# A change to a kernel

A Trainium2 kernel in Tile. Each change is traced through the code before it is run; then its result is given, and at the end why.

## The inputs

From the reference program:

~~~python
D_MODEL = 1024
BATCH = 1
SEQ = 256
DEPTH = 1
GLA_HEADS = 4
GLA_DK = 128
GLA_DV = 256
GLA_RANK = 16
GLA_TAU = 16.0
GLA_CHUNK = 64
GLA_QK = GLA_HEADS * GLA_DK
GLA_V = GLA_HEADS * GLA_DV
SGU_GROUPS = 8
SGU_CH = D_MODEL // SGU_GROUPS
SGU_W = SGU_GROUPS * SGU_CH
SGU_CHUNK = 128
PEER_HEADS = 8
PEER_NKEYS = 128
PEER_NEXP = PEER_NKEYS * PEER_NKEYS
PEER_DQ = 256
PEER_TOPK = 16
PEER_BLOCK = 128
EPS = 1e-6
IN_SIZES = (GLA_QK, GLA_QK, GLA_V, GLA_V, GLA_RANK, SGU_W, SGU_W, D_MODEL, D_MODEL)
IN_WIDTH = sum(IN_SIZES)
IN_SPLITS = [int(s) for s in np.cumsum(IN_SIZES)[:-1]]
DEPTH_2 = 2
GRID_W = 64
CTX_LEN = 256
ROPE_THETA = 10000.0
Q_BLOCK = 128
MLA_HEADS = 4
MLA_Q_RANK = 256
MLA_KV_RANK = 128
MLA_NOPE = 64
MLA_ROPE = 32
MLA_V = 64
DIFF_HEADS = 4
DIFF_QK = 32
DIFF_V = 2 * DIFF_QK
GQA_HEADS = 8
GQA_KV_HEADS = 2
GQA_DIM = 64
GQA_GROUP = GQA_HEADS // GQA_KV_HEADS
MIX_WIDTH = MLA_HEADS * MLA_V + DIFF_HEADS * DIFF_V + GQA_HEADS * GQA_DIM
def setup_inputs(seed=0):
    out = dict(first_inputs(seed))
    for name, value in second_inputs(seed + 1).items():
        if name != "x":
            out[name + "_2"] = value
    return out
def setup_inputs(seed=0):
    import zlib
    import numpy as np
    out = dict(_drawn_inputs(seed))
    spreads = {}
    factors = {'b_ada': 4.124,
     'norm1_w': 8.0,
     'w_alpha_up': 2.741,
     'b_alpha': 8.0,
     'gla_norm_w': 8.0,
     'sgu_ln_w': 8.0,
     'sgu_ln_b': 8.0,
     'sgu_b': 8.0,
     'norm2_w': 8.0,
     'peer_w_q': 8.0,
     'peer_keys1': 8.0,
     'peer_keys2': 8.0,
     'peer_down': 8.0,
     'peer_up': 8.0,
     'final_norm_w': 2.899,
     'g_attn_pre_2': 2.919,
     'g_mla_q_2': 8.0,
     'g_mla_kv_2': 6.572,
     'lambda_q2_2': 4.18,
     'lambda_k2_2': 7.059,
     'g_diff_sub_2': 24.616,
     'g_gqa_q_2': 8.0,
     'g_gqa_k_2': 8.0,
     'g_ffn_post_2': 2.893,
     'g_attn_post_2': 4.615,
     'lambda_q1_2': 8.0,
     'lambda_k1_2': 8.0}
    for name, (base, spread) in spreads.items():
        noise = np.random.default_rng([zlib.crc32(name.encode()), seed]).standard_normal(out[name].shape)
        drawn = base * np.exp(spread * noise) if base else spread * noise
        out[name] = __import__('jax').numpy.asarray(drawn.astype(out[name].dtype))
    for name, factor in factors.items():
        out[name] = (out[name] * factor).astype(out[name].dtype)
    return out
~~~

## The kernel

This version passes the check below. Parts that the changes do not touch are left out, as marked.

~~~python
import math
from contextlib import ExitStack, nullcontext
import numpy as np
import concourse.bass as bass
import concourse.tile as tile
from concourse import mybir
from concourse._compat import with_exitstack
F32 = mybir.dt.float32
F32R = mybir.dt.float32r
I32 = mybir.dt.int32
BF16 = mybir.dt.bfloat16
U32 = mybir.dt.uint32
# ... lines 13 to 16 left out
P = 128
T = 256
D = 1024
KD = 8
EPS = 1e-6
FFN = 2816
U = 1024
# ... lines 24 to 29 left out
CST = {}
# ... lines 31 to 36 left out
_layout(COLS, [("b_ada", 48), ("norm1", 8), ("norm2", 8), ("b_ada2", 96),
# ... lines 38 to 42 left out
_layout(CST, [("ident", 128), ("tri", 128), ("iota", 16),
              ("cs", 64), ("ss", 64), ("cl", 128), ("sl", 128)])
def drain(g):
    for _ in g:
        pass
def merge(*gens):
    live = [[0.0, i, g] for i, g in enumerate(gens)]
    while live:
        e = min(live)
        try:
            e[0] += next(e[2])
        except StopIteration:
            live.remove(e)
def together(*gens):
    live = [[0.0, i, g] for i, g in enumerate(gens)]
    now = 0.0
    while live:
# ... lines 60 to 63 left out
        try:
            e[0] += next(e[2])
        except StopIteration:
            live.remove(e)
def beside(main, side):
    now, at = 0.0, 0.0
    for y in main:
        now += y
        while at < now:
            z = next(side, None)
            if z is None:
# ... lines 75 to 77 left out
def slow(g, f):
    for y in g:
        yield y * f
def chain(*gens):
    for g in gens:
        yield from g
class Kern:
# ... lines 85 to 90 stand in the diff
        if self.dbg is not None and name in self.dbg:
            self.nc.sync.dma_start(out=self.dbg[name], in_=ap)
    def dump2(self, name, ts):
        if self.dbg is not None and name in self.dbg:
            for t in range(2):
                self.nc.sync.dma_start(out=self.dbg[name][:, t, :], in_=ts[t])
    def pool(self, ctx, name, bufs=1, **kw):
        p = ctx.enter_context(self.tc.tile_pool(name=name, bufs=bufs, **kw))
        if DBG_POOLS is not None:
            DBG_POOLS.append((name, p))
        return p
    def setup(self):
        nc, a = self.nc, self.a
        self.per = self.pool(self.ctx, "per")
        self.small = self.pool(self.ctx, "small", 4)
        self.raw = self.pool(self.ctx, "raw", 4)
        self.rowp = self.pool(self.ctx, "rowp", 2)
        self.ps = self.pool(self.ctx, "ps", 4, space=PSUM)
        self.acc = self.pool(self.ctx, "acc", 4, space=PSUM)
        per = self.per
        self.xt = per.tile([P, 2, D], F32, name="xt")
        self.cvec = per.tile([P, KD, 3], F32, name="cvec")
        self.cst = per.tile([P, CST["_n"]], F32, name="cst")
        self.cols = per.tile([P, COLS["_n"]], F32, name="cols")
        nc.sync.dma_start(out=self.cvec, in_=a["cvec"])
        for t in range(2):
            nc.sync.dma_start(out=self.xt[:, t, :], in_=a["x"][t * P:(t + 1) * P, :])
        nc.scalar.dma_start(out=self.cst, in_=a["cst"])
        nc.scalar.dma_start(out=self.cols, in_=a["cols"])
        self.ident = self.c("ident")
        self.iota = per.tile([P, 16], OHT, name="iota")
# ... lines 122 to 128 stand in the diff
        nc.scalar.activation(th, self.cvec, AF.Tanh, scale=0.5)
        nc.vector.scalar_tensor_tensor(self.sil, th, 1.0, self.cvec, op0=ALU.add, op1=ALU.mult)
        self.lhs1 = per.tile([P, KD, 32], F32, name="lhs1")
        self.lhs2 = per.tile([P, KD, 32], F32, name="lhs2")
        nc.vector.memset(self.lhs1, 0.0)
        nc.vector.memset(self.lhs2, 0.0)
        nc.vector.tensor_scalar(self.lhs1[:, :, 0:1], self.sil[:, :, 0:1], 0.5, None, op0=ALU.mult)
        nc.vector.tensor_scalar(self.lhs2[:, :, 0:2], self.sil[:, :, 1:3], 0.5, None, op0=ALU.mult)
        self.mod1 = per.tile([P, 1, 48], F32, name="mod1")
        self.mod2 = [per.tile([P, 2, 48], F32, name=f"mod2_{l}") for l in range(2)]
    def c(self, name):
        o, n = CST[name]
        return self.cst[:, o:o + n]
    def col(self, name, i=0, n=None):
        o, m = COLS[name]
        return self.cols[:, o + i:o + i + (m if n is None else n)]
# ... lines 145 to 147 left out
    def load(self, src, n=U):
        t = self.raw.tile([P, U], F32, tag="raw", name="raw")
        self.nc.sync.dma_start(out=t[:, :n], in_=src)
        return t
    def weight(self, src, n, split):
        nc = self.nc
        raw = self.load(src, n)
        if not split:
# ... lines 156 to 163 stand in the diff
        if len(x) == 1:
            return [(x[0], y[0])]
        return [(x[0], y[0]), (x[0], y[1]), (x[1], y[0])]
    @staticmethod
    def sl(op, f):
        return tuple(f(x) for x in op)
    def mm(self, out, prs, first, last):
        n = len(prs)
        for i, (l, r) in enumerate(prs):
            self.mm_last = self.nc.tensor.matmul(out, l, r, start=first and i == 0, stop=last and i == n - 1)
    def pst(self, shape, name="ps"):
        return self._ps(self.ps, shape, "ps", name)
    def _ps(self, pool, shape, tag, name):
# ... lines 177 to 180 left out
        for s in shape[1:]:
            n *= s
        v = t[:shape[0], :n]
        if len(shape) == 3:
            return v.rearrange("p (a b) -> p a b", a=shape[1])
        return v.rearrange("p (a b c) -> p a b c", a=shape[1], b=shape[2])
    def act_acc(self, name="acc"):
        return self.acc.tile([P, 512], F32, tag="acc", name=name)
    def ada_group(self, w, g, lhs, nv, mod, bias):
        nc = self.nc
        ps = self.pst([P, 512], "ada")
        for k in range(KD):
            for i in range(2):
                c0 = g * 2048 + i * U
                src = w[k * P:(k + 1) * P, c0:c0 + U]
                if self.adaraw is None:
                    raw = self.load(src)
                else:
                    raw = self.adaraw.tile([P, U], F32, tag="araw", name="araw", bufs=ARAW)
                    if self.held > 0:
                        self.held -= 1
                        nc.vector.tensor_copy(raw[:, 0:1], self.mod1[:, 0, 0:1])
                    nc.sync.dma_start(out=raw, in_=src)
                for q in range(2):
                    j = 2 * i + q
# ... lines 206 to 211 stand in the diff
        for c in range(4):
            nc.tensor.transpose(pt[:, c, :], s[:, c * 128:(c + 1) * 128], self.ident)
        for v in range(nv):
            nc.vector.tensor_tensor(
# ... lines 216 to 226 stand in the diff
                nc.sync.dma_start(out=raw, in_=w[k * P:(k + 1) * P, c0:c0 + U])
                s = self.sil[:, k, c:c + 1]
                if k == 0:
                    nc.vector.tensor_scalar(acc, raw, s, None, op0=ALU.mult)
# ... lines 231 to 242 stand in the diff
        if n <= POWN:
            nc.gpsimd.tensor_tensor(ss, ss, self.mhalf[:, :n], op=ALU.pow)
            return ss
        y = self.small.tile([P, 32], I32, tag="nwy", name="nwy", bufs=2)[:, :n]
        tt = self.small.tile([P, 32], F32, tag="nwt", name="nwt", bufs=2)[:, :n]
        nc.vector.tensor_scalar(y, ss.bitcast(I32), 1, None, op0=ALU.logical_shift_right)
        nc.vector.tensor_scalar(y, y, -1, 0x5F3759DF, op0=ALU.mult, op1=ALU.add)
        yf = y.bitcast(F32)
        for _ in range(3):
            nc.vector.tensor_mul(tt, yf, yf)
            nc.vector.scalar_tensor_tensor(tt, tt, -0.5, ss, op0=ALU.mult, op1=ALU.mult)
            nc.vector.scalar_tensor_tensor(yf, tt, 1.5, yf, op0=ALU.add, op1=ALU.mult)
        nc.vector.tensor_copy(ss, yf)
        return ss
# ... lines 257 to 263 stand in the diff
        for hf in range(2):
            ps = self.pst([P, 4, 128], "bc")
            for k in range(4):
                kk = hf * 4 + k
                nc.tensor.matmul(ps[:, k, :], colap[:, kk:kk + 1].to_broadcast([P, P]), self.ident,
                                 start=True, stop=True)
            nc.scalar.copy(row[:, hf * 512:(hf + 1) * 512], ps.rearrange("p a b -> p (a b)"))
        return row
    def operand(self, pool, shape, tag, split, bufs=None):
        kw = {} if bufs is None else {"bufs": bufs}
        if split:
            return (pool.tile(shape, F32R, tag=tag + "h", name=tag + "h", **kw),
                    pool.tile(shape, F32R, tag=tag + "l", name=tag + "l", **kw))
        return (pool.tile(shape, F32, tag=tag, name=tag, **kw),)
    def put(self, op, f, src, scale=1.0):
        nc = self.nc
        if scale == 1.0:
            nc.scalar.copy(f(op[0]), src)
        else:
            nc.scalar.activation(f(op[0]), src, AF.Copy, scale=scale)
        if len(op) == 2:
            if scale == 1.0:
                nc.vector.tensor_sub(f(op[1]), src, f(op[0]).bitcast(F32))
            else:
                nc.vector.scalar_tensor_tensor(f(op[1]), src, scale, f(op[0]).bitcast(F32),
                                               op0=ALU.mult, op1=ALU.subtract)
    def norm_T(self, x, s_col, b_col, op, name):
        nc = self.nc
        xn = []
        self.rs = []
        for t in range(2):
# ... lines 295 to 301 stand in the diff
            ps = self.pst([P, 2, T], "nT")
            for q in range(2):
                k = 2 * kp + q
                for t in range(2):
                    nc.tensor.transpose(ps[:, q, t * P:(t + 1) * P], xn[t][:, k * P:(k + 1) * P], self.ident)
            full = op[0][:, 2 * kp:2 * kp + 2, :]
            if len(op) == 2:
                full = self.scratch()[:, :2 * T].rearrange("p (q t) -> p q t", q=2)
            for q in range(2):
                k = 2 * kp + q
                if q == 0 and len(op) == 2:
                    nc.vector.tensor_scalar(full[:, q, :], ps[:, q, :], s_col[:, k:k + 1], b_col[:, k:k + 1],
                                            op0=ALU.mult, op1=ALU.add)
                else:
                    nc.scalar.activation(full[:, q, :], ps[:, q, :], AF.Identity,
                                         scale=s_col[:, k:k + 1], bias=b_col[:, k:k + 1])
# ... lines 318 to 320 left out
    def tok_T(self, xtok, op, scale=1.0):
        nc = self.nc
        for kp in range(4):
            ps = self.pst([P, 2, T], "tT")
            for q in range(2):
                k = 2 * kp + q
                for t in range(2):
                    nc.tensor.transpose(ps[:, q, t * P:(t + 1) * P], xtok(t)[:, k * P:(k + 1) * P], self.ident)
            self.put(op, lambda z: z[:, 2 * kp:2 * kp + 2, :], ps, scale)
            yield 0.6
    def urgent(self, on):
        return self.tc.high_priority(HPO) if on else nullcontext()
    def pinned(self, ins):
        return nullcontext() if ins is None else self.tc.issue_after(ins.ins)
    def tok_block(self, op, src, N, split, pool=None, tag=None, stagger=0, pin=None):
        pss = [self._ps(self.ps if pool is None else pool, [P, N], "ps" if tag is None else tag, f"blk{t}") for t in range(2)]
        nu = 4
        later = []
        for u in range(nu):
            w = self.weight(src[u], 2 * N, split)
# ... lines 341 to 347 left out
            with self.pinned(pin[1] if pin and u >= pin[0] else None):
                products(0)
                later.append(products)
                if u < nu - stagger:
                    later.pop()(1)
                elif u == nu - 1:
                    with self.pinned(self.mm_last if stagger else None):
# ... lines 355 to 357 left out
        self.blk = pss
    def block1(self):
        nc, a = self.nc, self.a
        with ExitStack() as cs:
            self.hilo = self.pool(cs, "hiloA", HILOA)
            A = self.pool(cs, "A", 17)
            self.scratch = lambda: A.tile([P, D], F32, tag="b4", name="scr")
            self.h2 = self.peer.tile([P, 2, D], F32, name="h2")
            drain(self.ada_group(a["w_ada"], 0, self.lhs1, 1, self.mod1, self.col("b_ada")))
            s1 = self.small.tile([P, 8], F32, tag="s1", name="s1", bufs=1)
            m = self.mod1[:, 0, :]
            nc.vector.scalar_tensor_tensor(s1, m[:, 8:16], 1.0, self.col("norm1"), op0=ALU.add, op1=ALU.mult)
            hT = self.operand(A, [P, KD, T], "hT", True, bufs=1)
            drain(self.norm_T(self.xt, s1, m[:, 0:8], hT, "n1"))
            ada = [self.ada_group(a["w_ada"], g, self.lhs1, 1, self.mod1, self.col("b_ada")) for g in (1, 2)]
            self.adaraw, self.held = A if ARAW else None, ARAW
            merge(self.proj1(A, hT), slow(chain(*ada, self.ada2_early()), ADA_SLOW))
            gate1 = self.bcast_row(self.scratch(), m[:, 16:24])
            self.s2 = self.small.tile([P, 8], F32, tag="s2", name="s2", bufs=1)
            nc.vector.scalar_tensor_tensor(self.s2, m[:, 32:40], 1.0, self.col("norm2"), op0=ALU.add, op1=ALU.mult)
            mT = self.operand(A, [P, KD, T], "hT", True, bufs=1)
            self.r2 = []
            def out():
# ... lines 381 to 384 left out
                for b in range(2):
                    yield from self.tok_block(mT, a["w1b"][12 + b], 512, True, self.acc, "acc", STAGA if b else 0)
                    ins = None
                    for t in range(2):
                        sl = slice(b * 512, (b + 1) * 512)
                        tmp = self.scratch()[:, :512]
                        with self.pinned(ins):
                            nc.vector.tensor_mul(tmp, self.blk[t], gate1[:, sl])
                            ins = nc.vector.tensor_add(self.xt[:, t, sl], self.xt[:, t, sl], tmp)
                        if b:
                            self.r2.append(self.tile_rstd(self.xt, t, "r2"))
            beside(out(), slow(self.ada2_rest, ADA_SLOW2))
            self.adaraw = None
            self.dump("xm", self.xt)
    def proj1(self, A, hT):
        nc, a = self.nc, self.a
        w1 = a["w1b"]
        split = True
# ... lines 403 to 421 left out
        ps = self.pst([P, T], "alr")
# ... lines 423 to 432 left out
        for t in range(2):
            pz = self.pst([P, 512], "z")
            nc.tensor.matmul(pz, aT[:, t * P:(t + 1) * P], w17, start=True, stop=True)
            az = self.scratch()[:, :512]
            nc.scalar.activation(az, pz, AF.Abs)
            nc.scalar.activation(az, az, AF.Exp, scale=-1.0)
            nc.scalar.activation(az, az, AF.Ln, bias=1.0)
# ... lines 440 to 447 left out
        for b in range(2):
            blk = yield from block(b)
            for t in range(2):
                nc.scalar.copy(v[t][:, b * 512:(b + 1) * 512], blk[t])
# ... lines 452 to 455 left out
        for hp in range(2):
            pg = self.pst([P, 2, T], "G")
# ... lines 458 to 466 left out
        for u in range(4):
            ps = self.pst([P, 2, T], "qk")
            for q in range(2):
                w = self.weight(a["w1a"][2 * u + q], U, split)
# ... lines 471 to 486 left out
        for b in range(2):
            blk = yield from block(2 + b)
            for t in range(2):
                th = self.scratch()[:, :512]
                nc.scalar.activation(th, blk[t], AF.Tanh, scale=0.5)
                nc.vector.scalar_tensor_tensor(silr[t][:, b * 512:(b + 1) * 512], th, 1.0, blk[t],
                                               op0=ALU.add, op1=ALU.mult)
# ... lines 494 to 500 left out
        for b in range(2):
            blk = yield from block(6 + b)
            for t in range(2):
                nc.scalar.activation(vg[t][:, b * 512:(b + 1) * 512], blk[t], AF.Gelu, accum_out=sm[:, t, b:b + 1])
        self.sgu(A, u_, vg, sm, lnw, lnb, sgum, osg)
        for b in range(2):
            blk = yield from block(8 + b)
            for t in range(2):
                th = self.scratch()[:, :512]
                nc.scalar.activation(th, blk[t], AF.Tanh, scale=0.5)
                sl = slice(b * 512, (b + 1) * 512)
                nc.vector.scalar_tensor_tensor(o[t][:, sl], th, 1.0, o[t][:, sl], op0=ALU.add, op1=ALU.mult)
# ... lines 513 to 522 left out
    def gla_core(self, A, qd, ki, kt, eG, v, o, msk):
# ... lines 524 to 538 left out
        for t in range(2):
# ... lines 540 to 543 left out
            for half in range(2):
# ... lines 545 to 551 left out
                if n < 3:
                    for hp in range(2):
                        pk = self.pst([P, 2, 256], "kv")
# ... lines 555 to 558 left out
                        for q in range(2):
# ... lines 560 to 562 left out
                            else:
                                g = eG[:, h, n * 64 + 63:n * 64 + 64]
                                nc.vector.scalar_tensor_tensor(S[:, h, :], S[:, h, :], g, pk[:, q, :],
                                                               op0=ALU.mult, op1=ALU.add)
            for i in range(2):
                nc.scalar.copy(o[t][:, i * 512:(i + 1) * 512], po[i])
    def gla_norm(self, A, o, glaw, silr):
        nc = self.nc
        self.dump2("o_raw", o)
        ss = self.small.tile([P, 2, 4], F32, tag="ssg", name="ssg", bufs=1)
        for t in range(2):
            for h in range(4):
                junk = self.rowp.tile([P, D], BF16, tag="junk", name="junk", bufs=1)
                nc.scalar.activation(junk[:, :256], o[t][:, h * 256:(h + 1) * 256], AF.Square,
                                     accum_out=ss[:, t, h:h + 1])
        self.rstd(ss.rearrange("p a b -> p (a b)"), 8, 256, "gla")
        nc.vector.tensor_scalar(ss, ss, 0.5, None, op0=ALU.mult)
        for t in range(2):
            for h in range(4):
                hs = slice(h * 256, (h + 1) * 256)
                nc.vector.scalar_tensor_tensor(o[t][:, hs], o[t][:, hs], ss[:, t, h:h + 1], glaw[:, hs],
# ... lines 584 to 586 left out
    def sgu(self, A, u_, vg, sm, lnw, lnb, sgum, osg):
# ... lines 588 to 592 left out
        for t in range(2):
            junk = self.rowp.tile([P, D], BF16, tag="junk", name="junk", bufs=1)
            nc.scalar.activation(junk, vg[t], AF.Square, bias=mu[:, t:t + 1], accum_out=vs[:, t:t + 1])
        self.rstd(vs, 2, D, "ln")
        for t in range(2):
            nc.vector.tensor_scalar(vg[t], vg[t], mu[:, t:t + 1], vs[:, t:t + 1], op0=ALU.add, op1=ALU.mult)
            nc.vector.tensor_mul(vg[t], vg[t], lnw)
            nc.vector.tensor_add(vg[t], vg[t], lnb)
        for gp in range(4):
            ps = self.pst([P, 2, 2, P], "sgu")
# ... lines 603 to 606 left out
            for q in range(2):
                g = 2 * gp + q
                for t in range(2):
                    nc.vector.scalar_tensor_tensor(osg[t][:, g * P:(g + 1) * P], ps[:, q, t, :], self.col("sgu_b", g, 1),
                                                   u_[t][:, g * P:(g + 1) * P], op0=ALU.add, op1=ALU.mult)
        self.dump2("o_sgu", osg)
    def queries(self, A, B):
        nc, a = self.nc, self.a
        hT = self.b2.tile([P, KD, T], F32R, tag="kdSxc", name="hT").bitcast(F32)
        b2 = self.mod1[:, 0, 24:32]
        first = [self.b2.tile([P, U], F32R, tag=f"kmTxc{x}", name="wq0").bitcast(F32) for x in "hl"]
        for f in range(2):
            nc.sync.dma_start(out=first[f], in_=a["w1a"][8 + f])
        banks = [[self._ps(self.acc, [P, 4, P], "acc", "h2r") for _ in range(2)] for _ in range(2)]
        for k in range(8):
            for i, c in enumerate((self.s2, b2)):
                nc.tensor.matmul(banks[k // 4][i][:, k % 4, :], c[:, k:k + 1].to_broadcast([P, P]), self.ident,
# ... lines 624 to 627 left out
        for t in range(2):
            r = self.r2[t]
            for hf in range(2):
# ... lines 631 to 634 left out
                ps = self.pst([P, 4, P], "nT")
                for q in range(4):
                    k = 4 * hf + q
                    nc.tensor.transpose(ps[:, q, :], self.h2[:, t, k * P:(k + 1) * P], self.ident)
                nc.scalar.copy(hT[:, 4 * hf:4 * hf + 4, t * P:(t + 1) * P], ps)
            yield 1.0
        self.dump("h2", self.h2)
        for h in range(8):
            ps = self.pst([P, 2, T], "q")
            ws = []
            for f in range(2):
                if h == 0:
                    w = first[f]
                else:
                    w = B.tile([P, U], F32, tag="wq", name="wq", bufs=WQB)
                    nc.sync.dma_start(out=w, in_=a["w1a"][8 + 2 * h + f])
                ws.append(w.rearrange("p (k n) -> p k n", k=8))
            qT = B.tile([P, 2, T], F32, tag="qT", name="qT", bufs=2)
            for sl in [slice(0, P), slice(P, T)] if h < QSPLIT else [slice(0, T)]:
# ... lines 654 to 656 left out
                nc.scalar.copy(qT[:, :, sl], ps[:, :, sl])
                for t in range(sl.start // P, sl.stop // P):
                    pc = self.pst([P, 2, P], "sc")
# ... lines 660 to 662 left out
                    nc.scalar.copy(self.scores[h, t], pc)
            yield 7.0
    def experts(self, A):
# ... lines 666 to 668 left out
        drain(self.winners(A, 0, 0))
        yield 6.0
        second = chain(*[self.winners(A, h, 1) for h in range(8)])
        for t in range(2):
            for h in range(8):
                ahead = self.winners(A, h + 1, 0) if t == 0 and h < 7 else iter(())
                for n in range(16):
# ... lines 676 to 678 left out
                    else:
                        next(ahead, None)
                    yield 1.46
                drain(ahead)
# ... lines 683 to 685 left out
            y2 = self.ring.tile([P, D], F32, tag="y2", name="y2", bufs=1)
            for s in range(P):
# ... lines 688 to 691 left out
                if s == 0:
                    self.slot = nc.vector.tensor_scalar(y2, r, w, None, op0=ALU.mult)
                else:
                    self.slot = nc.vector.scalar_tensor_tensor(y2, r, w, y2, op0=ALU.mult, op1=ALU.add)
                yield 1.46
            drain(second)
            if self.dbg is not None and "y2" in self.dbg:
                nc.sync.dma_start(out=self.dbg["y2"][:, t, :], in_=y2)
            nc.vector.tensor_mul(y2, y2, self.gate2)
            nc.vector.tensor_add(self.xt[:, t, :], self.xt[:, t, :], y2)
            r = self.tile_rstd(self.xt, t, "fin")
            nc.vector.scalar_tensor_tensor(self.xt[:, t, :], self.xt[:, t, :], r, self.fin, op0=ALU.mult, op1=ALU.mult)
        self.dump("idx", self.idx)
        self.dump("gate", self.gate)
        self.dump("xb", self.xt)
    def behind(self, g, n):
        with self.tc.issue_after(self.slot.ins):
            for _ in range(n):
                next(g, None)
# ... lines 711 to 721 left out
    def winners(self, A, h, t):
# ... lines 723 to 729 left out
        nc.vector.tensor_tensor(cand, v[:, 0, :].unsqueeze(2).to_broadcast([P, 16, 16]),
                                v[:, 1, :].unsqueeze(1).to_broadcast([P, 16, 16]), op=ALU.add)
# ... lines 732 to 739 left out
        nc.scalar.copy(ppf, pp)
        nc.scalar.copy(vif, vi)
# ... lines 742 to 750 left out
        self.idx_last = nc.vector.scalar_tensor_tensor(self.idx[:, t, h * 16:(h + 1) * 16], ix[:, 0, :], 128.0, ix[:, 1, :],
                                       op0=ALU.mult, op1=ALU.add)
        yield
    def dot_slot(self, t, s):
        nc = self.nc
        r = self.gather(self.a["down"], t, s)
        self.slot = nc.vector.scalar_tensor_tensor(r, r, 1.0, self.h2[:, t, :], op0=ALU.mult, op1=ALU.mult,
                                       accum_out=self.dot[:, t, s:s + 1])
# ... lines 759 to 774 left out
    def layer_consts(self, W, l):
# ... lines 776 to 779 left out
        rows = W.tile([P, n1 - n0], F32, tag="lrows", name="lrows")
# ... lines 781 to 792 left out
        nc.vector.scalar_tensor_tensor(d["nlam"], lam[:, 1:2], -lam_init, lam[:, 0:1], op0=ALU.add, op1=ALU.subtract)
        nc.vector.tensor_scalar(d["dsub"], d["dsub"], 1.0 - lam_init, None, op0=ALU.mult)
        return d
    def attn_cols(self, st, l, only_kv=False):
        nc = self.nc
        m = self.mod2[l][:, st["v"], :]
        n = st["n"]
        cc = self.b2.tile([P, 4, 8], F32, name=f"cc{n}{l}")
        nc.vector.scalar_tensor_tensor(cc[:, 0, :], m[:, 8:16], 1.0, self.col("apre", 8 * l, 8), op0=ALU.add, op1=ALU.mult)
        if only_kv:
            return cc
        nc.vector.tensor_mul(cc[:, 1, :], m[:, 16:24], self.col("apost", 8 * l, 8))
        nc.vector.scalar_tensor_tensor(cc[:, 2, :], m[:, 32:40], 1.0, self.col("fpre", 8 * l, 8), op0=ALU.add, op1=ALU.mult)
        nc.vector.tensor_mul(cc[:, 3, :], m[:, 40:48], self.col("fpost", 8 * l, 8))
        return cc
# ... lines 808 to 810 left out
    def rope(self, dst, src, H, hd, key, W, eng=None):
        eng = eng or self.nc.vector
        half = hd // 2
        cs = self.c("cs" if key == "s" else "cl").rearrange("p (t d) -> p t d", t=2)
        sn = self.c("ss" if key == "s" else "sl").rearrange("p (t d) -> p t d", t=2)
        t2 = self.w4(W, 1024).rearrange("p (t d) -> p t d", t=2)[:, :, :H * hd].rearrange("p t (h d) -> p t h d", h=H)
        for t in range(2):
            eng.tensor_tensor(t2[:, t, :, 0:half], src[:, t, :, half:hd],
                                    sn[:, t, 0:half].unsqueeze(1).to_broadcast([P, H, half]), op=ALU.mult)
            eng.tensor_tensor(t2[:, t, :, half:hd], src[:, t, :, 0:half],
                                    sn[:, t, half:hd].unsqueeze(1).to_broadcast([P, H, half]), op=ALU.mult)
            eng.tensor_tensor(src[:, t], src[:, t], cs[:, t, :].unsqueeze(1).to_broadcast([P, H, hd]), op=ALU.mult)
            for d, f in dst(t):
                eng.tensor_tensor(d, f(src[:, t]), f(t2[:, t]), op=ALU.add)
    def transposed(self, srcs, rows):
        ps = self.pst([rows, len(srcs), P], "tr")
        for i, s in enumerate(srcs):
            self.nc.tensor.transpose(ps[:, i, :], s, self.ident)
        return ps
    def lowrank(self, W, src, n, g, tag):
        nc = self.nc
        ss = self.small.tile([P, 2], F32, tag="ss", name="ss")
        cn = self.w4(W, 512).rearrange("p (t d) -> p t d", t=2)
        for t in range(2):
            junk = self.rowp.tile([P, D], BF16, tag="junk", name="junk", bufs=1)
            nc.scalar.activation(junk[:, :n], src[:, t, :], AF.Square, accum_out=ss[:, t:t + 1])
        r = self.rstd(ss, 2, n, tag)
        for t in range(2):
            nc.vector.scalar_tensor_tensor(cn[:, t, :n], src[:, t, :], r[:, t:t + 1], g, op0=ALU.mult, op1=ALU.mult)
        nf = n // P
        ct = self.w4(W, 512).rearrange("p (t d) -> p t d", t=2)
        ps = self.pst([P, nf, 2, P], "lr")
        for f in range(nf):
            for t in range(2):
                nc.tensor.transpose(ps[:, f, t, :], cn[:, t, f * P:(f + 1) * P], self.ident)
        nc.scalar.copy(ct[:, :nf, :], ps.rearrange("p f t c -> p f (t c)"))
        return ct
    def gqa_norm(self, W, src, H, g, tag, eng=None):
# ... lines 849 to 891 left out
        split, rope, n = st["split"], st["rope"], st["n"]
# ... lines 893 to 962 left out
        split, rope = st["split"], st["rope"]
# ... lines 964 to 1027 left out
        ps = self._ps(self.acc, [P, nk * T], "acc", "S")
# ... lines 1029 to 1033 left out
        nc.scalar.activation(pr, ps, AF.Exp, bias=st[:, 0:1], accum_out=st[:, 1:2])
# ... lines 1035 to 1041 left out
    def probT(self, pr, PT, qt, nk, eng):
        nc = self.nc
        ps = self.pst([P, 2 * nk, P], "PT")
        for j in range(2 * nk):
            nc.tensor.transpose(ps[:, j, :], pr[:, j * P:(j + 1) * P], self.ident)
        if eng:
            nc.scalar.copy(PT[:, :2 * nk, qt * P:(qt + 1) * P], ps)
        else:
            nc.vector.tensor_copy(PT[:, :2 * nk, qt * P:(qt + 1) * P], ps)
    def attn_diff(self, st, l, W, kvs, dd):
# ... lines 1052 to 1054 left out
        for h in range(4):
            PT = self.w4(W, 1024).rearrange("p (j q) -> p j q", j=4)
            rec = []
            for qt in range(2):
# ... lines 1059 to 1065 left out
                nc.vector.scalar_tensor_tensor(p0, p1, c[:, 0:1], p0, op0=ALU.mult, op1=ALU.add)
                rec.append(c[:, 1:2])
                self.probT(p0, PT, qt, nk, True)
                yield 2.0
            po = self.pst([P, 2, 64], "pd")
# ... lines 1071 to 1077 left out
    def attn_pair(self, st, W, yT, tile_i, qf, kf, vf, kvs):
# ... lines 1079 to 1081 left out
        for i in range(2):
            PT = self.w4(W, 1024).rearrange("p (j q) -> p j q", j=4)
            PTs.append(PT)
# ... lines 1085 to 1092 left out
        po = self.pst([P, T], "po")
# ... lines 1094 to 1099 left out
    def attention(self, st, l, W, kvs, yT, late):
        nc, d = self.nc, st["d"]
        def diff():
# ... lines 1103 to 1105 left out
            ss = self.small.tile([P, 8], F32, tag="ssd", name="ssd", bufs=2)
            ddf = dd.rearrange("p t h d -> p (t h) d")
            sqf = sq.rearrange("p t (h d) -> p t h d", h=4)
            for t in range(2):
                nc.scalar.activation(sqf[:, t], dd[:, t], AF.Square)
                nc.vector.reduce_sum(ss[:, 4 * t:4 * t + 4], sqf[:, t], axis=AX.X)
            self.rstd(ss, 8, 64, f"ds{l}")
            nc.vector.tensor_tensor(ddf, ddf, ss.unsqueeze(2).to_broadcast([P, 8, 64]), op=ALU.mult)
            nc.vector.tensor_tensor(ddf, ddf, d["dsub"].unsqueeze(1).to_broadcast([P, 8, 64]), op=ALU.mult)
            ps = self.pst([P, 2, 2, P], "ddT")
            for f in range(2):
                for t in range(2):
                    nc.tensor.transpose(ps[:, f, t, :], dd[:, t, 2 * f:2 * f + 2, :].rearrange("p h d -> p (h d)"), self.ident)
# ... lines 1119 to 1135 left out
        yield from together(slow(diff(), slowness),
                            chain(late, mla_pair(0), mla_pair(1), *[gqa_pair(hp) for hp in range(4)]))
    def post_bank(self, p, y, gv, t, b):
        nc = self.nc
        if "ss" not in p:
            p["ss"] = self.small.tile([P, 2, 2], F32, tag="ssp", name="ssp", bufs=2)
            p["tmp"] = [self.scratch() for _ in range(2)]
        sl = slice(b * 512, (b + 1) * 512)
        junk = self.rowp.tile([P, D], BF16, tag="junk", name="junk", bufs=1)
        nc.scalar.activation(junk[:, :512], y, AF.Square, accum_out=p["ss"][:, t, b:b + 1])
        nc.vector.tensor_mul(p["tmp"][t][:, sl], y, gv[:, sl])
    def post_end(self, p, x, name):
        nc = self.nc
        for t in range(2):
            r = self.small.tile([P, 1], F32, tag="ss1", name="ss1")
            nc.vector.tensor_add(r, p["ss"][:, t, 0:1], p["ss"][:, t, 1:2])
            self.rstd(r, 1, D, name)
            nc.vector.scalar_tensor_tensor(x[:, t, :], p["tmp"][t], r, x[:, t, :], op0=ALU.mult, op1=ALU.add)
    def layer(self, st, l, W, K, only_kv=False):
        nc, a = self.nc, self.a
        split = st["split"]
        x = st["x"]
        st["d"] = self.layer_consts(W, l)
        cc = self.attn_cols(st, l, only_kv)
        m = self.mod2[l][:, st["v"], :]
# ... lines 1161 to 1164 left out
        with self.urgent(split and HP & 8), self.pinned(None if split or only_kv else self.idx_last):
            drain(self.norm_T(x, cc[:, 0, :], m[:, 0:8], hT, "b"))
# ... lines 1167 to 1172 left out
        with ExitStack() as qs:
            Q = self.Q = self.pool(qs, f"Q{st['n']}{l}")
            if K is None:
# ... lines 1176 to 1181 left out
        side = st.get("side") if l == 0 else None
        if side:
            drain(st["mods"])
            self.upto(side, 2)
        gv = self.bcast_row(self.scratch(), cc[:, 1, :])
        p = {}
        for b in range(2):
            yield from self.tok_block(yT, a["w2o"][l, b], 512, split, self.acc, "acc", STAG if b and split else 0)
            with self.urgent(split and HP & 2):
                for t in range(2):
                    self.post_bank(p, self.blk[t], gv, t, b)
        if side:
            self.pin = (PINA, self.mm_last) if PINA < 4 else None
            drain(side)
            side = self.kvparts
        with self.urgent(split and HP & 2):
            self.post_end(p, x, "pa")
        self.dump(f"{st['n']}a{l}", x)
        yield 3.0
# ... lines 1201 to 1206 stand in the diff
        with ExitStack() as fs:
            F = self.pool(fs if split else self.cs, f"F{st['n']}{l}")
            if not split:
                self.gate2 = self.bcast_row(F.tile([P, D], F32, name="gate2"), self.mod1[:, 0, 40:48])
                self.fin = F.tile([P, D], F32, name="fin")
                nc.sync.dma_start(out=self.fin, in_=self.rowsrc("fin"))
            outer = self.hilo
            if split:
# ... lines 1215 to 1222 stand in the diff
                ps = self.pst([P, 2, T], "gu")
                for g in range(2):
                    w = self.weight(a["wgu"][l, ft, g], U, split)
                    wv = self.sl(w, lambda z: z.rearrange("p (k n) -> p k n", k=8))
                    for k in range(KD):
                        self.mm(ps[:, g, :], self.pairs(self.sl(wv, lambda z: z[:, k, :]),
                                                        self.sl(fT, lambda z: z[:, k, :])), k == 0, k == KD - 1)
                th = F.tile([P, T], F32, tag="fth", name="fth", bufs=2)
                nc.scalar.activation(th, ps[:, 0, :], AF.Tanh, scale=0.5)
                nc.vector.scalar_tensor_tensor(th, th, 1.0, ps[:, 0, :], op0=ALU.add, op1=ALU.mult)
                hid = self.operand(F, [P, T], "hid", split, bufs=3)
                if split:
                    h32 = F.tile([P, T], F32, tag="h32", name="h32", bufs=2)
                    nc.vector.scalar_tensor_tensor(h32, th, 0.5, ps[:, 1, :], op0=ALU.mult, op1=ALU.mult)
                    nc.scalar.copy(hid[0], h32)
# ... lines 1238 to 1241 left out
                wd = self.weight(a["wd"][l, ft], U, split)
                def products(t, ft=ft, hid=hid, wd=wd):
                    for b in range(2):
                        self.mm(banks[t][b], self.pairs(self.sl(hid, lambda z: z[:, t * P:(t + 1) * P]),
                                                        self.sl(wd, lambda z: z[:, b * 512:(b + 1) * 512])),
                                ft == 0, ft == NFT - 1)
                products(0)
                later.append(products)
                if ft < NFT - STAGF:
                    later.pop()(1)
                elif ft == NFT - 1:
                    with self.pinned(self.mm_last if STAGF else None):
                        for f in later:
                            f(1)
                if side and ft >= SIDE_FT:
                    next(side[0], None)
                yield 2.6 if split else 3.4
            drain(vec)
            self.hilo = outer
        if side:
            drain(side[0])
            self.pin = (PINB, self.mm_last) if PINB < 4 else None
            drain(side[1])
        p = {}
        with self.urgent(split and HP & 1):
            for t in range(2):
                for b in range(2):
                    self.post_bank(p, banks[t][b], gv, t, b)
            self.post_end(p, x, "pf")
        if side:
            drain(side[2])
# ... lines 1273 to 1275 left out
    def upto(g, n):
        for _ in range(n):
            next(g, None)
    def run(self):
# ... lines 1280 to 1282 left out
        def ada2(l, gs=range(3)):
            return chain(*[self.ada_group(a["w_ada2"][l], g, self.lhs2, 2, self.mod2[l], self.col("b_ada2", 48 * l, 48))
                           for g in gs])
        self.ada2_early = lambda: ada2(0, range(0, ADA_G))
        self.ada2_rest = ada2(0, range(ADA_G, 3))
        with ExitStack() as cs:
# ... lines 1289 to 1295 left out
            self.scratch = lambda: self.w4(W, D)
# ... lines 1297 to 1303 left out
            merge(self.experts(A), slow(ctx_gen(), CTX_SLOW))
        self.busy_pool = False
        with ExitStack() as cs:
            W = self.pool(cs, "Wx")
            self.scratch = lambda: self.w4(W, D)
# ... lines 1309 to 1315 stand in the diff
                nc.sync.dma_start(out=a["out"][t * P:(t + 1) * P, :], in_=self.xt[:, t, :])
@with_exitstack
def body(ctx, tc, a):
    Kern(ctx, tc, a).run()
def _rope_tables():
    f = np.float32
    t = np.arange(T)
    row, col = (t // 64).astype(f), (t % 64).astype(f)
    out = []
    for rot in (32, 64):
        q = rot // 4
        inv = (f(10000.0) ** (-np.arange(q, dtype=f) / f(q))).astype(f)
        ang = np.concatenate([row[:, None] * inv, col[:, None] * inv], axis=1).astype(f)
        c, s = np.cos(ang).astype(f), np.sin(ang).astype(f)
        for z in (np.concatenate([c, c], 1), np.concatenate([-s, s], 1)):
            out.append(z.reshape(2, P, rot).transpose(1, 0, 2).reshape(P, 2 * rot))
    return out
def _constants():
    i = np.arange(P)
    ident = np.eye(P, dtype=np.float32)
    low = i[:, None] <= i[None, :]
    same = (i[:, None] // 64) == (i[None, :] // 64)
    tri = np.where(low & same, np.float32(1 / 16), np.float32(0))
    iota = np.broadcast_to(np.arange(16, dtype=np.float32), (P, 16))
    cst = np.concatenate([ident, tri, iota] + _rope_tables(), axis=1).astype(np.float32)
    msk = np.stack([low & same, low], 1).astype(np.int32)
    return np.ascontiguousarray(cst), np.ascontiguousarray(msk)
# ... lines 1343 to 1349 left out
def _layout_inputs(i):
# ... lines 1351 to 1355 left out
    r["cst"], r["msk"] = _constants()
    r["cols"] = c([_col(i["b_ada"][0]), _col(i["norm1_w"][0]), _col(i["norm2_w"][0])]
# ... lines 1358 to 1365 left out
    r["w_ada"] = i["w_ada"][0]
# ... lines 1367 to 1381 left out
    r["w_ada2"] = i["w_ada_2"]
    wa, wb, wc, wo, gu, wd = [], [], [], [], [], []
    for l in range(2):
        w = i["w_in_2"][l]
        q_a, ckv, dq, dk, dv, gq, gk, gv = (w[:, s:e] for s, e in (
            (0, 256), (256, 416), (416, 672), (672, 928), (928, 1184), (1184, 1696), (1696, 1824), (1824, 1952)))
        wa.append(_units(c([ckv, dk], 1)))
        wb.append(_units(c([dv, gk, gv], 1)))
        wc.append(np.stack([_units(c([q_a, dq], 1)), _units(gq)]))
        wo.append(np.stack([_units(i["w_out_2"][l][:, 512 * j:512 * (j + 1)]) for j in range(2)]))
        g = i["w_ffn_gate_2"][l].reshape(8, P, NFT, P).transpose(2, 1, 0, 3)
        up = i["w_ffn_up_2"][l].reshape(8, P, NFT, P).transpose(2, 1, 0, 3)
        gu.append(np.stack([g, up], 1).reshape(NFT, 2, P, U))
        wd.append(i["w_ffn_down_2"][l].reshape(NFT, P, D))
# ... lines 1396 to 1402 left out
BLKP = lambda k: (k.acc, "acc")
HILOA = 3
RING = 7
ARAW = 4
# ... lines 1407 to 1409 left out
GQ_POOL = 1
DIFF_SLOW = 1.0
DIFF_SLOWC = 0.5
PACE0 = False
POWN = 16
# ... lines 1415 to 1424 stand in the diff
QSPLIT = 1
WQB = 9
ADA_SLOW2 = 5.0
LL = 0
SGP = True
HP = 0
# ... lines 1431 to 1437 stand in the diff
def kernel(**inputs):
    import concourse.bacc as _bacc
    from concourse.bass_utils import run_bass_kernel_spmd as _run
    laid = _layout_inputs(inputs)
    nc = _bacc.Bacc("TRN2", target_bir_lowering=False, num_devices=1)
# ... lines 1443 to 1447 left out
    if DBG is not None:
# ... lines 1449 to 1453 left out
~~~

## The check

Each version is built for the chip and then run in the instruction-level simulator with its race detector on. The run must end, and the outputs must be finite and agree with the reference within bounds. A version can fail by a data race, a semaphore race, a deadlock, NaN or inf, wrong values, a read of memory that it has not written, or a refusal by the build. The simulator fills memory that was never written with NaN and refuses most reads of bytes that still belong to an earlier tile. Tile gives a tile its slot at its first write; tiles of one tag take their slots in the order in which the code first writes them, while other ready work may be reordered; a deadlock over slots is found when the kernel is built.

## Change 1, to the kernel above

~~~diff
--- before.py
+++ after.py
@@ -85,6 +85,7 @@
     def __init__(self, ctx, tc, a):
         self.busy_pool = False
         self.adaraw = None
+        self.hold = []
         self.tc, self.nc, self.a, self.ctx = tc, tc.nc, a, ctx
         self.dbg = a.get("_dbg")
     def dump(self, name, ap):
@@ -122,7 +123,7 @@
         nc.scalar.copy(self.iota, self.c("iota"))
         self.mhalf = per.tile([P, 16], F32, name="mhalf")
         nc.vector.memset(self.mhalf, -0.5)
-        self.half = per.tile([P, 1], F32, name="half")
+        self.half = per.tile([P, 32], F32, name="half")
         nc.vector.memset(self.half, 0.5)
         th = self.small.tile([P, KD, 3], F32, tag="cv", name="cvt")
         self.sil = per.tile([P, KD, 3], F32, name="sil")
@@ -156,8 +157,11 @@
             return (raw,)
         hi = self.hilo.tile([P, U], F32R, tag="whi", name="whi")
         lo = self.hilo.tile([P, U], F32R, tag="wlo", name="wlo")
-        nc.scalar.copy(hi[:, :n], raw[:, :n])
-        nc.vector.tensor_sub(lo[:, :n], raw[:, :n], hi[:, :n].bitcast(F32))
+        act, dve = self.hold.pop(0) if self.hold else (None, None)
+        with self.pinned(act):
+            nc.scalar.copy(hi[:, :n], raw[:, :n])
+        with self.pinned(dve):
+            nc.vector.tensor_sub(lo[:, :n], raw[:, :n], hi[:, :n].bitcast(F32))
         return hi, lo
     @staticmethod
     def pairs(x, y):
@@ -206,6 +210,10 @@
                     nc.tensor.matmul(ps[32 * j:32 * j + 32, :], lhs[:, k, :], raw[:, q * 512:(q + 1) * 512],
                                      start=k == 0, stop=k == KD - 1)
             yield 1.2
+        self.ada_cols(ps, g, nv, mod, bias)
+        yield 1.0
+    def ada_cols(self, ps, g, nv, mod, bias):
+        nc = self.nc
         s = self.scratch()[:, :512]
         nc.scalar.copy(s, ps)
         pt = self.pst([P, 4, 128], "adat")
@@ -216,11 +224,11 @@
                 mod[:, v, g * 16:(g + 1) * 16].rearrange("p (j c) -> p j c", j=4),
                 pt.rearrange("p c (j w) -> p j c w", j=4)[:, :, :, v],
                 bias[:, g * 16:(g + 1) * 16].rearrange("p (j c) -> p j c", j=4), op=ALU.add)
-        yield 1.0
     def ada_vec(self, pool, w, g, c, mod, bias):
         nc = self.nc
+        accs = []
         for i in range(2):
-            acc = pool.tile([P, U], F32, tag="adacc", name="adacc", bufs=1)
+            acc = pool.tile([P, U], F32, tag="adacc", name="adacc", bufs=2)
             for k in range(KD):
                 c0 = g * 2048 + i * U
                 raw = pool.tile([P, U], F32, tag="vraw", name="vraw", bufs=VRAW)
@@ -231,12 +239,13 @@
                 else:
                     nc.vector.scalar_tensor_tensor(acc, raw, s, acc, op0=ALU.mult, op1=ALU.add)
                 yield
-            pt = self.pst([P, 8], "adat")
-            for k in range(8):
-                nc.tensor.matmul(pt[:, k:k + 1], acc[:, k * P:(k + 1) * P], self.half, start=True, stop=True)
-            j = g * 16 + i * 8
-            nc.vector.tensor_tensor(mod[:, j:j + 8], pt, bias[:, j:j + 8], op=ALU.add)
-            yield
+            accs.append(acc)
+        ps = self.pst([P, 512], "ada")
+        for j in range(4):
+            nc.tensor.matmul(ps[32 * j:32 * j + 32, :], self.half, accs[j // 2][:, j % 2 * 512:j % 2 * 512 + 512],
+                             start=True, stop=True)
+        self.ada_cols(ps, g, 1, mod, bias)
+        yield
     def rstd(self, ss, n, dim, name):
         nc = self.nc
         nc.vector.tensor_scalar(ss, ss, 1.0 / dim, EPS, op0=ALU.mult, op1=ALU.add)
@@ -257,7 +266,7 @@
     def tile_rstd(self, x, t, name):
         ss = self.small.tile([P, 1], F32, tag="ss1", name="ss1")
         junk = self.rowp.tile([P, D], BF16, tag="junk", name="junk", bufs=1)
-        self.nc.scalar.activation(junk, x[:, t, :], AF.Square, accum_out=ss)
+        self.sq_ins = self.nc.scalar.activation(junk, x[:, t, :], AF.Square, accum_out=ss)
         return self.rstd(ss, 1, D, name)
     def bcast_row(self, row, colap):
         nc = self.nc
@@ -295,7 +304,7 @@
             r = self.tile_rstd(x, t, name)
             self.rs.append(r)
             j = self.scratch()
-            nc.vector.tensor_scalar(j, x[:, t, :], r, None, op0=ALU.mult)
+            self.xn_ins = nc.vector.tensor_scalar(j, x[:, t, :], r, None, op0=ALU.mult)
             xn.append(j)
         yield 2.0
         for kp in range(4):
@@ -1201,6 +1210,7 @@
         fT = self.operand(W, [P, KD, T], "bT", split)
         with self.urgent(split and HP & 4):
             drain(self.norm_T(x, cc[:, 2, :], m[:, 24:32], fT, "f"))
+        self.hold = [(self.sq_ins if HOLDA else None, self.xn_ins)] * (HOLD if split else 0)
         yield 3.0
         gv = self.bcast_row(self.scratch(), cc[:, 3, :])
         banks = [[self.act_acc(f"f{t}{b}") for b in range(2)] for t in range(2)]
@@ -1215,8 +1225,8 @@
                 self.hilo = self.pool(fs, f"hiloF{l}", 5)
             later = []
             vec = iter(())
-            if side:
-                vec = chain(*[self.ada_vec(F, a["w_ada2"][1], g, 1, self.mod2[1][:, 0, :], self.col("b_ada2", 48, 48))
+            if side and VEC:
+                vec = chain(*[self.ada_vec(F, a["w_ada2"][1], g, 1, self.mod2[1], self.col("b_ada2", 48, 48))
                               for g in (1, 2)])
             for ft in range(NFT):
                 self.upto(vec, VN)
@@ -1309,7 +1319,7 @@
             self.hilo = self.pool(cs, "hiloC", 3)
             sx = dict(n="x", x=self.xt, v=0, split=True, rope=True, other=self.sc)
             sx["side"] = self.layer(self.sc, 1, W, self.b2, only_kv=True)
-            sx["mods"] = chain(iter([ADA1_AT]), slow(ada2(1, (0,)), ADA1_SLOW))
+            sx["mods"] = chain(iter([ADA1_AT]), slow(ada2(1, (0,) if VEC else range(3)), ADA1_SLOW))
             merge(self.layer(sx, 0, W, None), sx["mods"])
             drain(self.layer(sx, 1, W, None))
             for t in range(2):
@@ -1415,10 +1425,13 @@
 SECOND_AT = 60
 OHT = BF16
 CTX_SLOW = 1.4
-ADA1_AT = 20.0
+ADA1_AT = 40.0
 ADA1_SLOW = 2.0
 W4C = 6
 STAG = 2
+VEC = True
+HOLD = 5
+HOLDA = True
 VRAW = 2
 VN = 2
 STAGA = 3
@@ -1431,7 +1444,7 @@
 HPO = None
 PINA = 4
 PINB = 4
-STAGF = 3
+STAGF = 4
 SIDE_FT = 2
 DBG = None
 DBG_POOLS = None
~~~

### Trace

1. The diff in order.
   - `__init__`: adds `self.hold = []`.
   - `setup`: `self.half` grows from [P, 1] to [P, 32] in pool `per`, filled by the same memset.
   - `weight`: each split weight pops a pair from `hold` and pins the ScalarE copy and the VectorE subtract to it. Tags `whi`, `wlo`.
   - `ada_group`: the tail moves into `ada_cols`; the last `yield 1.0` stays in the generator.
   - `ada_vec`: `adacc` goes from bufs=1 to 2. Eight N=1 matmuls become four 32-row matmuls into a [P, 512] PSUM tile, followed by `ada_cols`.
   - `tile_rstd`, `norm_T`: record `sq_ins` and `xn_ins`.
   - `layer`: sets `hold` after the FFN norm; adds `VEC`; passes `self.mod2[1]` whole.
   - `run`: the `mods` groups depend on `VEC`.
   - Constants: `ADA1_AT` 40, `VEC` True, `HOLD` 5, `HOLDA` True, `STAGF` 3 to 4.

2. `self.half`: do all 32 columns hold data before the first read? `nc.vector.memset(self.half, 0.5)` covers the whole tile in `setup`, long before `ada_vec`. The growth is 124 bytes of data per partition. Closed.

3. `hold`: can it be read before it is set, or name a missing instruction? It is `[]` from `__init__`, so the weights of `block1` get `(None, None)` and `pinned(None)` is a null context. In `layer` it is set after `drain(self.norm_T(...))`, which has by then assigned both `sq_ins` (through `tile_rstd`) and `xn_ins`. For a non-split layer the list is multiplied by 0.

4. Can these pins form a cycle? Each edge runs from a later-traced copy or subtract back to an earlier-traced norm instruction on the same engine: `sq_ins` on ScalarE, `xn_ins` on VectorE. Five entries serve gate, up and down of ft 0, then gate and up of ft 1. In the loop `side[0]` is advanced only at `ft >= SIDE_FT`, which is 2, so it takes none. The norm reads x, the mod columns and scratch, and none of these come from the held weights. No return path appears in the printed lines.

5. `ada_cols` inside `ada_group`: the body is moved unchanged, contains no yield, and rebinds `nc`. The arguments `ps, g, nv, mod, bias` cover every free name it uses. Closed.

6. `ada_vec` indices. In `ada_group`, j = 2*i + q covers columns i*1024 + q*512. The new matmul for j=0 reads `accs[0][:, 0:512]`, j=1 `accs[0][:, 512:1024]`, j=2 `accs[1][:, 0:512]` and j=3 `accs[1][:, 512:1024]`, which is the same order. Row 32*j of `ps` holds the half-weighted partition sum. After the transposes, `pt[:, c, 32*j]` lands at mod column g*16 + 4*j + c. The old code put column block k of half i at g*16 + 8*i + k; with k = 4*q + c these agree. `mod[:, v, ...]` with v=0 needs the [P, 2, 48] tile, and that is now what is passed.

7. Operand legality there: the output is [32, 512] fp32, one bank, starting at partitions 0, 32, 64 and 96. The Trainium skill's PSUM page says that a start matmul clears bits over the bank and only the quadrants written, so four `start=True` groups in different quadrants do not disturb each other. All 128 rows of `ps` are written before `nc.scalar.copy(s, ps)`.

8. `adacc` slots: the two tiles of g=1 fill both slots. The first tile of g=2 needs the release of the g=1 tile, whose last readers are matmuls traced before it. The generator now yields 17 times per group, 34 in all, and `VN` = 2 over 22 trips allows 44, so the work also fits before `drain(vec)`. The added SBUF is 4 KiB in `F`; the total cannot be formed from the printed lines.

9. `STAGF` = 4: which tiles stay alive over the tail of the FFN? NFT = 2816/128 = 22. For ft = 0, `products(0)` runs, `later` gets one entry, and `ft < NFT - STAGF` (0 < 18) pops it and runs `products(1)` at once. The middle trip ft = 10 does the same. At ft = 17 the test 17 < 18 still holds. From ft = 18 the test fails, so 18, 19, 20 and 21 accumulate in `later`; all four `products(1)` are traced at ft = 21.

10. Each deferred closure keeps its `hid` through the default argument `hid=hid`, and the matmuls for t=1 read `z[:, t * P:(t + 1) * P]` of it. The tile is made by `self.operand(F, [P, T], "hid", split, bufs=3)`: three slots for `hidh` and three for `hidl` when split, or three for `hid` when not. Before the change the deferred set was 19, 20 and 21, exactly three tiles. Now it is four.

11. Do the four need to be alive at once, or may the scheduler run `products(1)` of ft 18 early to free its slot? At ft = 21 the deferred calls stand under `with self.pinned(self.mm_last if STAGF else None)`. `self.mm_last` at that point is the last matmul of `products(0)` of ft 21, set in `mm`. `issue_after` adds an edge from that matmul to every TensorE instruction in the block, so `products(1)` of ft 18 must come after it.

12. Following the waits: `products(0)` of ft 21 reads `hid` 21. The first write of `hid` 21 (for split, `nc.scalar.copy(hid[0], h32)`) needs a slot. The slots belong to `hid` 18, 19 and 20, and none is released until its `products(1)` has read it. Those reads wait for `products(0)` of ft 21. The ring is closed: hid 21 write, slot of hid 18, `products(1)` of 18, `mm_last` of 21, hid 21 write.

13. Does anything break the ring? The slot count is the literal `bufs=3`, and no printed line raises it. Lines 1238 to 1241 are left out, but they stand after the tile is made and cannot change its slots. `STAGF` is used without a `split` condition, so context layer 0 reaches the same ring first, and layers 0 and 1 of x repeat it.

14. Other tags at the tail: `hiloF` has 5 slots. Down weights 18, 19 and 20 hold three, gate and up of 21 pass through the other two, and down 21 then makes four. For the non-split case `raw` has 4 slots: three are held, one is shared by gate and up, and then down 21 takes it. These fit, so `hid` is the binding resource.

15. Weighing: the `hid` ring follows from a literal slot count and an explicit pin, holds on every schedule, and should show when the build allocates slots. The 4 KiB in `F` is only a possible refusal. The values of the reworked `ada_vec` trace correctly. The forecast is a deadlock over the `hid` slots, found at build time.

Verdict before the run: it deadlocks (chance of passing: 3 in 100).

### Result

The version deadlocked.

~~~text
DeadlockException: Deadlock detected!
Tile raw_7782 (needed by I-7783, InstDMACopy from kernel.py::151) is waiting for a slot of tag 'raw' (without tag= or offset=, a tile's tag is its name) of pool 'raw' (bufs=4); all of that tag's slots are held by raw_6594, raw_6674, raw_6749, raw_6829.
Tile hid_6797 (needed by I-6798, InstTensorScalarPtr from kernel.py::1250) is waiting for a slot of tag 'hid' (without tag= or offset=, a tile's tag is its name) of pool 'Fxc0' (bufs=3); all of that tag's slots are held by hid_6557, hid_6637, hid_6717.
Tile lrows_9250 (needed by I-9251, InstDMACopy from kernel.py::790) is waiting for a slot of tag 'lrows' (without tag= or offset=, a tile's tag is its name) of pool 'Wx' (bufs=1); all of that tag's slots are held by lrows_7696.
If the tiles on a line above must be live at the same time, raise bufs= for their tag or give some of them another tag.
  line 1463, in kernel: with tile.TileContext(nc, schedule_with_timeline_sim=True) as tc:
~~~

## Trying a fix

Steps 9 to 12 found this fault. `hid_6797` is the tile of ft 21, and its holders `hid_6557`, `hid_6637` and `hid_6717` are those of ft 18 to 20 in `Fxc0`, bufs=3. `STAGF` = 4 needs four slots, for `hid` and for `hidh` and `hidl`.

~~~diff
--- before.py
+++ after.py
@@ -1241,5 +1241,5 @@
                 nc.scalar.activation(th, ps[:, 0, :], AF.Tanh, scale=0.5)
                 nc.vector.scalar_tensor_tensor(th, th, 1.0, ps[:, 0, :], op0=ALU.add, op1=ALU.mult)
-                hid = self.operand(F, [P, T], "hid", split, bufs=3)
+                hid = self.operand(F, [P, T], "hid", split, bufs=max(3, STAGF))
                 if split:
                     h32 = F.tile([P, T], F32, tag="h32", name="h32", bufs=2)
~~~

With four slots, ft 21 takes the slot of ft 17, whose `products(1)` is traced in its own trip without the pin, so the ring opens. The `raw` and `lrows` waits should clear behind it. The cost is 1 KiB per partition in a context `F` and 2 KiB in a split one, beside the 4 KiB of `adacc`. The main risk is a space refusal in the experts phase; a tight `hiloF` is a smaller one. Chance of passing: 77 in 100.

The patched version passed the check.

The run confirms that the build no longer deadlocks and that the space held; the patched version was not run on a chip. The patch cures the fault and keeps `STAGF` = 4. It gives up 1 KiB per partition in a context `F` and 2 KiB in a split one. No run tested the hunks of the change alone. The forecast's step from ft 21 to the slot of ft 17 holds by the printed lines.

## Why change 1 failed

The deciding rule comes from the message and the code: when a pinned block holds back the last readers of several tiles of one tag until an instruction that itself needs the newest of those tiles, that tag needs a slot for each of them, the newest tile included. Before the change these lines were protected by `STAGF = 3`, which deferred three trips and so fitted the literal `bufs=3`. The `raw` and `lrows` lines were consequences: neither tag was given a slot by the patch, and the build passed.

On a chip. The build stops while the instructions are being ordered, so no program exists and nothing reaches a chip.

The trace in hindsight. Steps 9 to 12 decided it, and they hold. Recounted: 22 − 4 = 18, 2·8 + 1 = 17 yields per group, 34 against 44 advances. Step 1 gives the old matmuls of `ada_vec` for one half only: there were eight in each of the two halves, so sixteen per group become four.

The failing run settles step 13's claim that a non-split layer meets the ring first, since the message names pool 'Fxc0'. It also supports step 14's finding that `raw` fits the tail, because raw_6829, numbered after hid_6797, did get a slot.

The passing run bears out step 4 on the `hold` pins, step 6 on the values of `ada_vec`, step 14 on the weight tags of the split layers and step 15 on space: the patched version keeps all of these and passed with 4 KiB more for `adacc` and the added `hid` slots.

To carry over. When a change raises the number of deferred consumers that are pinned behind the last producer, count the tiles each deferred closure keeps alive and compare that with the `bufs` of every tag involved, in this kernel `hid` as well as the weight tags.
